# A change to a kernel

A Trainium2 kernel in raw Bass. Each change is traced through the code before it is run; then its result is given, and at the end why.

## The inputs

From the reference program:

~~~python
D_MODEL = 1024
BATCH = 1
SEQ = 512
DEPTH = 2
EPS = 1e-6
DA_HEADS = 8
DA_QK_DIM = 64
DA_V_DIM = 2 * DA_QK_DIM
DA_WIDTH = DA_HEADS * DA_V_DIM
Q_BLOCK = 128
ML_HEADS = 4
ML_QK_DIM = 128
ML_V_DIM = 256
ML_WIDTH = ML_HEADS * ML_V_DIM
ML_CHUNK = 128
CONV_WIDTH = 4
SG_GROUPS = 8
SG_CHUNK = 128
SG_WIDTH = 2 * D_MODEL
SG_GROUP_DIM = SG_WIDTH // SG_GROUPS
EVEN_SIZES = (
    DA_HEADS * 2 * DA_QK_DIM,
    DA_HEADS * 2 * DA_QK_DIM,
    DA_WIDTH,
    DA_WIDTH,
    2 * ML_HEADS * ML_QK_DIM,
    ML_WIDTH,
    ML_HEADS,
    ML_HEADS,
    ML_WIDTH,
    ML_WIDTH,
)
EVEN_IN = sum(EVEN_SIZES)
ODD_SIZES = (SG_WIDTH, SG_WIDTH, SG_WIDTH)
ODD_IN = sum(ODD_SIZES)
DEPTH_2 = 1
N_META = 16
CONV_WIDTH_2 = 3
D_CONV = D_MODEL
CONV_GROUPS = 16
SB_HEAD_DIM = 64
SB_HEADS = 16
D_ATTN = SB_HEADS * SB_HEAD_DIM
N_BRANCH = 2
D_IN = 3 * D_CONV + 3 * D_ATTN + N_BRANCH * D_MODEL
D_FF = 2816
RMS_EPS = 1e-6
_drawn_inputs = setup_inputs
def setup_inputs(seed=0):
    out = dict(first_inputs(seed))
    for name, value in second_inputs(seed + 1).items():
        if name != "x":
            out[name + "_2"] = value
    return out
def setup_inputs(seed=0):
    import zlib
    import numpy as np
    out = dict(_drawn_inputs(seed))
    spreads = {}
    factors = {'l0_b_igate': 64.0,
     'l0_conv_b': 3.16,
     'l0_lambda_q2': 5.565,
     'l0_lambda_k2': 27.493,
     'b_gate_2': 8.0,
     'l0_lambda_q1': 64.0,
     'l0_lambda_k1': 64.0}
    for name, (base, spread) in spreads.items():
        noise = np.random.default_rng([zlib.crc32(name.encode()), seed]).standard_normal(out[name].shape)
        drawn = base * np.exp(spread * noise) if base else spread * noise
        out[name] = __import__('jax').numpy.asarray(drawn.astype(out[name].dtype))
    for name, factor in factors.items():
        out[name] = (out[name] * factor).astype(out[name].dtype)
    return out
~~~

## The kernel

This version passes the check below. Parts that the changes do not touch are left out, as marked.

~~~python
import math
from contextlib import ExitStack
import concourse.bass as bass
from concourse import mybir
ALU = mybir.AluOpType
ACT = mybir.ActivationFunctionType
F32 = mybir.dt.float32
F32R = mybir.dt.float32r
BF16 = mybir.dt.bfloat16
AX_X = mybir.AxisListType.X
P = 128
EPS = 1e-6
# ... lines 13 to 43 left out
):
    _, T, D = x.shape
    KD = D // P
    NT = T // P
# ... lines 48 to 52 left out
    QD = l0_lambda_q1.shape[0]
    HD = D // (2 * QD)
    HM = l0_b_igate.shape[0]
# ... lines 56 to 61 left out
    GROWS = 32 + HM
    MAP = [slice(c * QD, (c + 1) * QD) for c in range(2)]
# ... lines 64 to 88 left out
    for r, rows in enumerate(ROWS):
        at = 0
# ... lines 91 to 95 left out
    with ExitStack() as ctx:
        def sem(name):
            return ctx.enter_context(nc.semaphore(name))
        def sems(stage, names):
            return {n: sem(f"{stage}_{n}") for n in names.split()}
# ... lines 101 to 117 left out
        ones = sb(const, "ones", [P, P])
# ... lines 119 to 161 left out
        A = region(2 * KD * TA * 4)
# ... lines 163 to 189 left out
        r_nm = sb(b_, "r_nm", [GROWS, T], F32R)
        r_iw = sb(b_, "r_iw", [GROWS, T], F32R)
        r_mt = sb(again(A, (2 * KD - 1) * T * 4), "r_mt", [GROWS, T], F32R)
# ... lines 193 to 196 left out
        g_nm = sb(a_, "g_nm", [HM, T])
        g_iw = sb(a_, "g_iw", [HM, T])
        g_mt = sb(a_, "g_mt", [HM, T])
# ... lines 200 to 222 left out
        kl = [sb(r, f"kl{i}", [P, 2, T], F32R) for i, r in enumerate((a_, w_))]
        ysb = sb(again(W, 224352 - 187488), "ysb", [P, T])
        w_ = again(W)
        def turns(*tensors):
            at, ends, made = w_[1], [], []
# ... lines 228 to 291 left out
        s_vt = sb(w_, "s_vt", [P, 2, NT, P])
        s_vm = sb(w_, "s_vm", [2 * NM, NP, P])
        s_vmp = sb(w_, "s_vmp", [P, 2, P])
# ... lines 295 to 306 left out
        s_aT = sb(w_, "s_aT", [P, 2, NT, P])
        s_aTm = sb(w_, "s_aTm", [P, P])
# ... lines 309 to 330 left out
        oo, aux = oa[:, 0:1, :], oa[:, 1:2, :]
# ... lines 332 to 335 left out
        x_in = [sem(f"x_in{t}") for t in range(NT)]
        raw_in = [sem(f"raw_in{s}") for s in range(NSLOT)]
        hi_done = sem("hi_done")
        lo_done = sem("lo_done")
# ... lines 340 to 346 stand in the diff
        DA = sems("diff", "qhi khi qk v vturned vtok tanh zs scores nmax exp probs turned probsT pv square o mean power "
                          "scaled oturned y yhi ylo")
        ML = sems("mlstm", "conv_in conv silu_t qk v vturned vtok kturned ktok rows spread dmask enm products weights "
                           "update state den num tanh_o h square sums mean power diag spread_r tanh_z zs y yhi "
                           "ylo")
        SV = sems("spatial", "loaded masked turned half gelu sums mean power")
        SU = sems("gating", "gelu tanh z scaled mixed y yhi ylo")
        MX = sems("mix", "half q k v b c x g conv vturned vtok z log w a turned probsT pv o ychi yclo pc "
                         "meta_step ahi alo pa mhi mlo")
        GATE_STEP = {name: i + 1 for i, name in enumerate("f log rows weights turned columns".split())}
        LAM_STEP = {name: i + 1 for i, name in enumerate("dots products exp lam".split())}
        META_STEP = {name: i + 1 for i, name in enumerate(
            "even scores logs weights probs turned probsT values out".split())}
        HL = sems("halo", "step")
        SETUP_META = {name: i + 1 for i, name in enumerate("square power scaled turned rounded split".split())}
        HALO_STEP = {name: i + 1 for i, name in enumerate(
            "part kept whole added turned square1 sum1 mean1 power1 square2 sum2 mean2 power2 split".split())}
        FF = sems("ffn", "half u conv gelu y yhi ylo")
# ... lines 365 to 372 left out
        HN, FN = TA // 2, TF // 2
# ... lines 374 to 384 left out
        def column(name, k=0):
            r, at = col[name]
            return cols[r][:, bass.ds(at + k, 1)]
# ... lines 388 to 444 left out
        def _(pool):
            for m in (ident, ident_b, mask_le, mask_lt, mask_ge, mask_meta):
                pool.memset(m[:], 0.0)
            zeros = pool.memset(own_head[:], 1.0)
            zeros.then_inc(S["zeros"], 1)
            pool.wait_ge(S["zeros"], 1)
# ... lines 451 to 463 left out
            pool.affine_select(out=own_head[:, QD:P], in_=own_head[:, QD:P], compare_op=ALU.is_ge, fill=0.0, base=-NM,
                               pattern=[[0, QD]], channel_multiplier=1).then_inc(S["consts"], 1)
            for r in (1, 2):
                for name, src in ROWS[r]:
                    a = col[name][1]
                    pool.dma_start(vrow[a:a + src.shape[0], r, :], src).then_inc(S["rows_in"], 16)
            pool.dma_start(mt[:, :], meta_tokens_2).then_inc(S["meta_in"], 16)
            pool.dma_start(gmeta[:, :], g_pre_mix_2[0].partition_broadcast(NM)).then_inc(S["meta_in"], 16)
# ... lines 472 to 475 left out
            def row_power(ready, n, dst, src, done):
                pool.wait_ge(ready, n)
                rows, width = src.shape
                eps(pool.tensor_scalar(src, src, EPS, None, ALU.add))
                pool.tensor_tensor(dst, src, half[0:rows, 0:width], ALU.pow).then_inc(done, 1)
            def power1(q, t):
                row_power(N["summed"], NT * (q - 1) + t + 1, n_rs[:, t:t + 1], n_ms[:, t:t + 1], N["power1"])
            def power2(q, t):
                row_power(N["squared"], NT * q + t + 1, n_rs[:, NT + t:NT + t + 1], n_ms[:, NT + t:NT + t + 1],
                          N["power2"])
            pool.wait_ge(S["ones"], 1)
# ... lines 487 to 492 stand in the diff
                power(ML["mean"], ML["power"], i + 1)
            for t in range(NT):
                power1(1, t)
                power2(1, t)
# ... lines 497 to 515 left out
            row_power(HL["step"], HALO_STEP["mean1"], hl_rs[:, 0, :], hl_ms[:, 0, :], HL["step"])
            power1(3, 2)
            row_power(HL["step"], HALO_STEP["mean2"], hl_rs[:, 1, :], hl_ms[:, 1, :], HL["step"])
# ... lines 519 to 524 left out
        def _(act):
# ... lines 526 to 553 left out
            def round_row(q, t):
                act.wait_ge(N["turned"], NT * q + t + 1)
# ... lines 556 to 560 left out
            act.wait_ge(S["ones"], 1)
# ... lines 562 to 568 left out
            for j, v in enumerate((l0_lambda_q1, l0_lambda_k1, l0_lambda_q2, l0_lambda_k2)):
                act.dma_start(lamv[:, j, :], v.rearrange("(a d) -> a d", a=1)).then_inc(S["first_in"], 16)
            round_row(0, 2)
            round_row(0, 3)
            for name, src in ROWS[0]:
                a = col[name][1]
                act.dma_start(vrow[a:a + src.shape[0], 0, :], src).then_inc(S["first_in"], 16)
            for j, v in enumerate((l0_b_igate, l0_b_fgate)):
                act.dma_start(bif[:, j:j + 1], v.rearrange("(d a) -> d a", a=1)).then_inc(S["first_in"], 16)
            split(G_0 + 2)
            act.wait_ge(S["meta_in"], 32)
            act.activation(squares0[0:NM, :], mt[:], ACT.Square, scale=D ** -0.5,
                           accum_out=m_ms[:, 0:1]).then_inc(S["meta_step"], 1)
            split(G_0 + AHEAD)
            finished(G_0)
            act.activation(gate[:], pj[0:2 * HM, 0, :], ACT.Copy).then_inc(G["copied"], 1)
            act.wait_ge(G["copied"], 1)
            act.dma_start(gf[:], gate[HM:2 * HM, :]).then_inc(G["moved_f"], 16)
            act.wait_ge(S["meta_step"], SETUP_META["turned"])
            act.activation(x_hi[:, :, 0:NM], rb[:, 0, 0:KD * NM].rearrange("p (k t) -> p k t", k=KD),
                           ACT.Copy).then_inc(S["meta_step"], 1)
            def gate_steps(b):
                if b == 1:
                    act.wait_ge(G["step"], GATE_STEP["f"])
                    link(act.activation(gt[:], gf[:], ACT.Abs))
                    link(act.activation(gt[:], gt[:], ACT.Exp, scale=-1.0))
                    act.activation(gt[:], gt[:], ACT.Ln, bias=1.0).then_inc(G["step"], 1)
                if b == 3:
                    act.wait_ge(G["step"], GATE_STEP["rows"])
# ... lines 598 to 603 left out
                    ins.then_inc(G["step"], 1)
# ... lines 605 to 611 left out
            def square_o(hd):
                act.wait_ge(DA["pv"], (hd + 1) * NT)
                for t in range(NT):
                    at = slice(t * P, (t + 1) * P)
# ... lines 616 to 620 left out
            def head(hd, par, prev=True, prev2=True):
                for b in range(4):
# ... lines 623 to 650 left out
                    if not prev and b == 1:
                        act.wait_ge(S["lam_step"], LAM_STEP["products"])
                        act.activation(lame[:], aux[:, 0, 8:10], ACT.Exp).then_inc(S["lam_step"], 1)
# ... lines 654 to 660 left out
            def taken(b):
                finished(M_0 + b)
                src = pj[:, (M_0 + b) % 2, :]
                if b < 2:
                    act.activation(m_cvin0[:, b, KW - 1:KW - 1 + T], src, ACT.Copy).then_inc(ML["conv_in"], 1)
# ... lines 666 to 699 left out
            act.activation(o_sb[:], oo[:, 0, :], ACT.Copy).then_inc(DA["o"], 1)
# ... lines 701 to 705 left out
            act.activation(m_enm0[:], oo[:, 0, :], ACT.Exp, scale=-1.0).then_inc(ML["enm"], 1)
# ... lines 707 to 724 left out
            def ml_head(hd):
# ... lines 726 to 732 left out
                act.activation(m_cvin[:, 0, KW - 1:KW - 1 + T], bk(0), ACT.Copy).then_inc(ML["conv_in"], 1)
# ... lines 734 to 858 left out
            def weights(pr, d):
                n, j = (d + 1) * P, pr * NT + d
                act.wait_ge(MX["w"], j + 1)
                need(act, MX["turned"], j)
                act.activation(s_am[:], s_e[:, :, 0:NM], ACT.Exp)
                act.activation(s_a[:, :, 0:n], s_e[:, :, NM:NM + n], ACT.Exp).then_inc(MX["a"], 1)
            def take(t, p, par, hf, first, src=None):
# ... lines 866 to 872 left out
                elif t == 2:
# ... lines 874 to 876 left out
                    at = slice(NM + hf * FN, NM + (hf + 1) * FN)
# ... lines 878 to 1054 left out
        def _(pe):
# ... lines 1056 to 1094 left out
            def part(n, dst, hi, lo, tok, done=None, start=True):
                slot, _ = weight_slot(n, 0, 0)
                pe.wait_ge(lo_done, n + NSLOT + 1)
                for k in range(KD):
                    pe.matmul(dst, w_hi[:, slot, k, :], hi[:, k, tok], start=(start and k == 0), stop=False,
                              skip_group_check=True)
                    pe.matmul(dst, w_hi[:, slot, k, :], lo[:, k, tok], start=False, stop=False,
                              skip_group_check=True)
                    ins = pe.matmul(dst, w_lo[:, slot, k, :], hi[:, k, tok], start=False, stop=(k == KD - 1),
                                    skip_group_check=True)
# ... lines 1105 to 1184 left out
            def scores(hd, qt, par):
                j, n = hd * NT + qt, (qt + 1) * P
                q, k, lo, new = qs[par], km[par], kl[par], slice(qt * P, (qt + 1) * P)
# ... lines 1188 to 1190 left out
                for c in range(2):
                    pe.matmul(zz[:, c, 0:n], q[:, c, new], k[:, c, 0:n], start=True, stop=False, skip_group_check=True)
                    pe.matmul(zz[:, c, 0:n], q[:, c, new], lo[:, c, 0:n], start=False, stop=False,
                              skip_group_check=True)
                for c in range(2):
                    ins = pe.matmul(zz[:, c, qt * P:n], ident_b[:], mask_le[:], start=False, stop=True,
                                    skip_group_check=True)
# ... lines 1198 to 1313 left out
            for c in range(NT):
                ins = pe.matmul(zz[:, 0, c * P:(c + 1) * P], ident_b[:], mask_ge[:], start=False, stop=(c == NT - 1),
                                skip_group_check=True)
# ... lines 1317 to 1330 left out
            pe.matmul(tt[:, 0, :], m_sel0[:], r_iw[:], start=True, stop=True).then_inc(ML["spread"], 1)
            pe.wait_ge(DA["o"], HD)
            pe.matmul(oo[:, 0, :], m_sel0[:], r_mt[:], start=True, stop=True).then_inc(ML["spread"], 1)
# ... lines 1334 to 1336 left out
            for c, dst in enumerate((zz, tt, oo)):
                if c == 1:
                    pe.wait_ge(ML["weights"], 2)
# ... lines 1340 to 1358 left out
            for c in range(1, NT):
                ch = slice(c * P, (c + 1) * P)
                ins = pe.matmul(zz[:, 1, ch], m_c0[:, c - 1, P:2 * P], m_qw[:, 0, ch], start=False, stop=(c == NT - 1),
                                skip_group_check=True)
# ... lines 1363 to 1376 left out
            def ml_head(hd):
# ... lines 1378 to 1394 left out
                pe.wait_ge(ML["conv_in"], hd * 2 + 1)
                proj(2)
                pe.wait_ge(ML["rows"], hd + 1)
                pe.matmul(tt[:, 0, :], m_sel[:], r_iw[:], start=True, stop=True).then_inc(ML["spread"], 1)
                pe.matmul(oo[:, 0, :], m_sel[:], r_mt[:], start=True, stop=True).then_inc(ML["spread"], 1)
                pe.matmul(zz[:, 0, :], m_sel[:], r_nm[:], start=True, stop=True)
                for c in range(NT):
                    ins = pe.matmul(zz[:, 0, c * P:(c + 1) * P], ident_b[:], mask_ge[:], start=False, stop=(c == NT - 1),
                                    skip_group_check=True)
                ins.then_inc(ML["spread"], 1)
                pe.wait_ge(ML["conv_in"], hd * 2 + 2)
# ... lines 1406 to 1417 left out
                pe.wait_ge(ML["weights"], hd * 2 + 2)
# ... lines 1419 to 1479 left out
            ins.then_inc(SV["turned"], 1)
            for b, dst in enumerate((oo, aux)):
                ins = pe.matmul(dst[:, 0, :], ones[0:1, :], brow[:, b * NT:(b + 1) * NT, :], start=True, stop=True)
            ins.then_inc(SV["turned"], 1)
# ... lines 1484 to 1510 left out
            def halves(n, it, per, half_done, hi, lo, at, width, free, ready=None, middle=None):
                if ready:
                    for hf in range(2):
                        free(hf)
                    toks = [slice(at + hf * width, at + (hf + 1) * width) for hf in range(2)]
                    abreast(ready, [(n, pj[:, hf, 0:width], hi, lo, toks[hf], tile_done if hf else half_done)
# ... lines 1517 to 1520 left out
                for hf in range(2):
# ... lines 1522 to 1524 left out
                    tok = slice(at + hf * width, at + (hf + 1) * width)
                    dst = pj[:, hf, 0:width]
                    for k in range(KD):
                        pe.matmul(dst, w_hi[:, slot, k, :], hi[:, k, tok], start=(k == 0), stop=False)
                        pe.matmul(dst, w_hi[:, slot, k, :], lo[:, k, tok], start=False, stop=False)
                        ins = pe.matmul(dst, w_lo[:, slot, k, :], hi[:, k, tok], start=False, stop=(k == KD - 1))
                    ins.then_inc(tile_done if hf else half_done, 1)
            def pair_scores(pr, d, par):
# ... lines 1533 to 1535 left out
                rows = [slice(c * QD, (c + 1) * QD) for c in range(2)]
# ... lines 1537 to 1540 left out
                for c, r in enumerate(rows):
                    pe.matmul(zz[:, c, 0:meta + n], s_q[r, par, q0:q0 + P], s_k[r, par, NM - meta:NM + n],
                              start=True, stop=False, skip_group_check=True)
                if d == NT - 2:
                    for c, r in enumerate(rows):
                        pe.matmul(zz[:, c, NM + n:2 * NM + n], s_q[r, par, q0 + P:q0 + 2 * P], s_k[r, par, 0:NM],
                                  start=False, stop=False, skip_group_check=True)
                for c in range(2):
                    ins = pe.matmul(zz[:, c, meta + d * P:meta + n], ident_b[:], mask_lt[:], start=False, stop=True,
                                    skip_group_check=True)
                ins.then_inc(MX["z"], 1)
            def turn_pair(pr, d):
# ... lines 1553 to 1558 left out
                        ins = pe.transpose(tr[:, c, k * P:(k + 1) * P], s_a[:, c, k * P:(k + 1) * P], ident[:])
                ins.then_inc(MX["turned"], 1)
            def pair_values(pr, d, par):
                j, at = pr * NT + d, slice(d * P, (d + 1) * P)
                pe.wait_ge(MX["probsT"], j + 1)
# ... lines 1564 to 1576 stand in the diff
                    if hf:
                        pe.wait_ge(*x_ready(2, NT - 1))
                    for t in range(NSLOT):
                        if hf and t >= 2:
                            pe.wait_ge(MX["q" if t == 2 else "v"], 1)
                        at, width = (0, FN) if t in (1, 2) else (A0, HN)
                        part(P_0 + t, FIRST_BANKS[t][hf][:, 0:width], x_hi, x_lo,
                             slice(at + hf * width, at + (hf + 1) * width), tile_done if hf else MX["half"])
# ... lines 1585 to 1589 left out
            def pair(p, par, prev=True, prev2=True, first=False):
                for t in range(8):
# ... lines 1592 to 1611 left out
                        if t == 0:
                            first_four(turn_v)
                    else:
                        at, width = (0, FN) if t in (1, 2) else (A0, HN)
# ... lines 1616 to 1621 stand in the diff
                            turn_pair(p - 2, NT - 1)
                        if t and prev:
# ... lines 1624 to 1634 stand in the diff
                    if odd:
                        pe.wait_ge(MX["meta_step"], META_STEP["even"])
                    else:
                        pe.wait_ge(MX["vtok"], NP)
                        pe.matmul(aux[0:MA, 0, 0:HS * NM], ident_b[0:MA, 0:MA],
                                  mask_meta[:].unsqueeze(1).to_broadcast([MA, HS, NM]), start=True, stop=True)
                    for hh, p, r in heads[odd::2]:
                        ins = pe.matmul(aux[0:MA, 0, hh * NM:(hh + 1) * NM], s_qm[r, p, :], s_km[r, p, :],
                                        start=False, stop=(hh == HS - 1), skip_group_check=True)
                    ins.then_inc(MX["meta_step"], 1)
                if t == 2:
                    pe.wait_ge(MX["meta_step"], META_STEP["probs"])
# ... lines 1647 to 1649 left out
                    ins.then_inc(MX["meta_step"], 1)
                if t == 3:
                    pe.wait_ge(MX["meta_step"], META_STEP["probsT"])
# ... lines 1653 to 1655 left out
                    ins.then_inc(MX["meta_step"], 1)
# ... lines 1657 to 1660 left out
            def branch(t):
                def free(hf):
                    if t:
                        pe.wait_ge(MX["pc"], 2 * t - 1 + hf)
                    else:
                        pe.wait_ge(MX["g"], 4 * NP - 1 + hf)
# ... lines 1667 to 1672 stand in the diff
            branch(1)
            pair_scores(p, 0, 1)
            pe.wait_ge(MX["meta_step"], META_STEP["weights"])
            turn_pair(p - 1, NT - 1)
            branch(2)
            pair_values(p - 1, NT - 1, 0)
# ... lines 1679 to 1683 left out
            pair_values(p, 0, 1)
            branch(4)
            pair_scores(p, 2, 1)
            pe.wait_ge(MX["meta_step"], META_STEP["out"])
            turn_pair(p, 1)
            branch(5)
            pair_values(p, 1, 1)
# ... lines 1691 to 1694 left out
            pair_values(p, 2, 1)
            def items(n, dst, ks, half_done=None):
                slot, _ = weight_slot(n, 0, 0)
                pe.wait_ge(lo_done, n + NSLOT + 1)
                for k in ks:
                    pe.wait_ge(MX["alo"], k + 1)
                    for hf in range(2):
                        to, tok = dst[:, hf, 0:HN], slice(hf * HN, (hf + 1) * HN)
                        pe.matmul(to, w_hi[:, slot, k, :], a_hi[:, k, tok], start=(k == 0), stop=False,
                                  skip_group_check=True)
                        pe.matmul(to, w_hi[:, slot, k, :], a_lo[:, k, tok], start=False, stop=False,
                                  skip_group_check=True)
                        ins = pe.matmul(to, w_lo[:, slot, k, :], a_hi[:, k, tok], start=False, stop=(k == KD - 1),
                                        skip_group_check=True)
# ... lines 1709 to 1716 left out
            pair_values(p, NT - 1, 1)
# ... lines 1718 to 1727 left out
            def halo(n, pair):
                for j in range(NSLOT):
                    slot, _ = weight_slot(n + j, 0, 0)
                    k = n + j - W_0
                    for nh in range(2):
                        w = slice(nh * (KD // 2), (nh + 1) * (KD // 2))
                        pe.matmul(pair[0:2 * MA, nh, :], mcat[:, k, :], w_hi[:, slot, w, :], start=(j == 0), stop=False,
                                  skip_group_check=True)
                        ins = pe.matmul(pair[0:MA, nh, :], mcat[:, k, 0:MA], w_lo[:, slot, w, :], start=False,
                                        stop=(j == NSLOT - 1), skip_group_check=True)
                ins.then_inc(HL["step"], 1)
# ... lines 1739 to 1743 left out
            def halo_turn():
                pe.wait_ge(N["gained"], 2 * NT + 2)
                pe.wait_ge(HL["step"], HALO_STEP["added"])
                for k in range(KD):
                    ins = pe.matmul(oa[:, 0, 2 * KD * MA + k * MA:2 * KD * MA + (k + 1) * MA],
                                    hl_t[:, k * P:(k + 1) * P], sel8[:], start=True, stop=True, skip_group_check=True)
                ins.then_inc(HL["step"], 1)
            def halo_sum(n):
                pe.wait_ge(HL["step"], HALO_STEP[f"square{n + 1}"])
                pe.matmul(oa[:, 0, n * KD * MA:(n + 1) * KD * MA], ones[:], hl_s[:].rearrange("p k t -> p (k t)"),
                          start=True, stop=True, skip_group_check=True).then_inc(HL["step"], 1)
            def w_turn(t):
                if t == 1:
                    pe.wait_ge(HL["step"], HALO_STEP["mean2"])
                turn_row(3, t)
            def w_free(t):
                if t == 2:
                    pe.wait_ge(MX["pa"], 3 * KD)
                if t == 3:
                    pe.wait_ge(HL["step"], HALO_STEP["kept"])
# ... lines 1764 to 1768 left out
            def first_ups():
                pe.wait_ge(*x_ready(3, 1))
                pe.wait_ge(HL["step"], HALO_STEP["split"])
# ... lines 1772 to 1797 left out
            project(N_0, KF, 4, f_hi, f_lo, n_free, lambda k: pe.wait_ge(FF["ylo"], k + 1), at=lambda k: k % NSLOT)
        @block.vector
        def _(dve):
# ... lines 1801 to 1804 left out
            dve.memset(half[:], -0.5).then_inc(S["ones"], 1)
# ... lines 1806 to 1836 left out
            def diagonals(hi, lo, done):
                link(dve.tensor_copy(rs_hi[:], rstd[:, 0:NT]))
                link(dve.tensor_tensor(rs_lo[:], rstd[:, 0:NT], rs_hi[:].bitcast(F32), ALU.subtract))
                for dst, r in ((hi, rs_hi), (lo, rs_lo)):
# ... lines 1841 to 1854 left out
            dve.wait_ge(S["meta_in"], 32)
            dve.wait_ge(S["meta_step"], SETUP_META["power"])
            dve.scalar_tensor_tensor(xmeta[:], mt[:], m_ms[:, 1:2], gmeta[:], ALU.mult,
                                     ALU.mult).then_inc(S["meta_step"], 1)
            split(G_0 + AHEAD)
            dve.wait_ge(S["turned"], 1)
            for r, n in enumerate(nrows):
                ins = dve.tensor_copy(cols[r][:], tt[:, 0, r * P:r * P + n])
            ins.then_inc(S["copied"], 1)
            for j in range(2):
                link(dve.tensor_tensor(lamp[:, j, :], lamv[:, 2 * j, :], lamv[:, 2 * j + 1, :], ALU.mult))
            dve.tensor_reduce(lamd[:], lamp[:], AX_X, ALU.add).then_inc(S["lam_step"], 1)
            dve.wait_ge(S["copied"], 1)
# ... lines 1868 to 1874 left out
            dve.wait_ge(S["meta_step"], SETUP_META["rounded"])
            raw_meta = rb[:, 0, KD * NM:2 * KD * NM].rearrange("p (k t) -> p k t", k=KD)
            dve.tensor_copy(hmf[:], raw_meta[:, :, A0:NM])
            dve.tensor_tensor(x_lo[:, :, 0:NM], rb[:, 0, 0:KD * NM].rearrange("p (k t) -> p k t", k=KD),
                              x_hi[:, :, 0:NM].bitcast(F32), ALU.subtract).then_inc(S["meta_step"], 1)
            def gate_steps(b):
                if b == 0:
                    dve.wait_ge(G["copied"], 1)
                    dve.tensor_scalar(gi[:], gate[0:HM, :], bif[:, 0:1], None, ALU.add)
                    dve.wait_ge(G["moved_f"], 16)
                    dve.tensor_scalar(gf[:], gf[:], bif[:, 1:2], None, ALU.add).then_inc(G["step"], 1)
                if b == 2:
                    dve.wait_ge(G["step"], GATE_STEP["log"])
# ... lines 1888 to 1894 left out
                    for c in range(NT):
                        ch, end = slice(c * P, (c + 1) * P), slice((c + 1) * P - 1, (c + 1) * P)
                        link(dve.tensor_tensor_scan(gm[:, ch], ga[:, ch], ga[:, ch], mprev[:, c:c + 1], ALU.max, ALU.max))
                        link(dve.tensor_tensor(mprev[:, c + 1:c + 2], gb[:, end], gm[:, end], ALU.add))
# ... lines 1899 to 1905 stand in the diff
                dve.wait_ge(G["step"], GATE_STEP["turned"])
                dve.tensor_copy(acol[:], aux[:, 0, 0:NT * HM].rearrange("p (c m) -> p c m", c=NT))
                dve.tensor_copy(wcol[:], aux[:, 0, NT * HM:2 * NT * HM].rearrange("p (c m) -> p c m",
                                                                                  c=NT)).then_inc(G["step"], 1)
# ... lines 1910 to 1916 left out
            def combine(hd, qt):
# ... lines 1918 to 1922 left out
                need(dve, DA["turned"], j)
                dve.scalar_tensor_tensor(pa[:, 0:n], pr[:, 0, 0:n], linv[:, 0:1], pr[:, 1, 0:n], ALU.mult,
                                         ALU.subtract).then_inc(DA["probs"], 1)
            def copy_turned(hd, qt):
                j = hd * NT + qt
                dve.wait_ge(DA["turned"], j + 1)
                need(dve, DA["pv"], j)
                dve.tensor_copy(paT[:, 0:qt + 1, :].rearrange("p a b -> p (a b)"),
                                tt[:, 0, 0:(qt + 1) * P]).then_inc(DA["probsT"], 1)
            def rest_q(hd, par):
                q = qs[par]
                dve.wait_ge(DA["qhi"], hd + 1)
                for c in range(2):
                    ins = dve.tensor_tensor(q[MAP[1 - c], c, :], pj[MAP[c], D_0 % 2, :], q[MAP[c], c, :].bitcast(F32),
                                            ALU.subtract)
                ins.then_inc(DA["qk"], 1)
            def rest_k(hd, par):
                dve.wait_ge(DA["khi"], hd + 1)
                for c, r in enumerate(MAP):
                    ins = dve.tensor_tensor(kl[par][r, c, :], pj[r, (D_0 + 1) % 2, :], km[par][r, c, :].bitcast(F32),
# ... lines 1943 to 1954 left out
            def copy_o_mean(hd, copied=False):
                dve.wait_ge(DA["square"], hd + 1)
                dve.tensor_scalar(ms[:, 0:NT], o_ms[:], 1.0 / P, EPS, ALU.mult, ALU.add).then_inc(DA["mean"], 1)
                if not copied:
                    dve.tensor_copy(o_sb[:], oo[:, 0, :]).then_inc(DA["o"], 1)
# ... lines 1960 to 1967 left out
            def head(hd, par, prev=True, prev2=True):
                for b in range(4):
# ... lines 1970 to 1985 left out
                    if b == 1:
                        rest_q(hd, par)
                    if b == 2:
                        rest_k(hd, par)
# ... lines 1990 to 1999 stand in the diff
                        output(hd - 2, par)
                    if b == 3 and prev:
                        maxima(hd - 1, NT - 1)
                    if b == 3 and prev2:
                        rest_output(hd - 2)
                    if b == 3:
                        dve.wait_ge(DA["vturned"], hd + 1)
# ... lines 2007 to 2017 stand in the diff
            dve.wait_ge(S["lam_step"], LAM_STEP["lam"])
            head(1, 1, prev2=False)
            with dve.Fori(0, HD // 2 - 1) as i:
                link.loop(i, 2 * 4 * 4)
# ... lines 2022 to 2031 left out
            dve.tensor_tensor(m_sel0[:], ident[0:GROWS, 0:1].to_broadcast([GROWS, P]),
                              ident[0:GROWS, 32:33].to_broadcast([GROWS, P]), ALU.add).then_inc(ML["rows"], 1)
# ... lines 2034 to 2066 left out
            def conv(hd, c):
                blk = hd + c * HM
                dve.wait_ge(ML["conv_in"], hd * 2 + (c + 1))
# ... lines 2070 to 2082 left out
            def ml_weight_inter(hd, spread):
# ... lines 2084 to 2086 left out
                dve.scalar_tensor_tensor(m_qw[:, 0, :], m_qT[:], 0.5 * QSCALE, tt[:, 0, :], ALU.mult,
                                         ALU.mult).then_inc(ML["weights"], 1)
            def ml_weight_inner(hd, kd):
                dve.wait_ge(ML["products"], hd + 1)
                dve.wait_ge(ML["dmask"], hd + 1)
                dve.scalar_tensor_tensor(m_qw[:, 1, :], zz[:, 1, :], 0.25 * QSCALE,
                                         kd[:, 1].rearrange("p a b -> p (a b)"), ALU.mult,
                                         ALU.mult).then_inc(ML["weights"], 1)
# ... lines 2095 to 2130 left out
            def ml_head(hd):
# ... lines 2132 to 2134 left out
                dve.tensor_tensor(m_sel[:], ident[0:GROWS, bass.ds(hd, 1)].to_broadcast([GROWS, P]),
                                  ident[0:GROWS, bass.ds(hd + 32, 1)].to_broadcast([GROWS, P]),
                                  ALU.add).then_inc(ML["rows"], 1)
# ... lines 2138 to 2242 left out
            dve.wait_ge(SV["turned"], 1)
            dve.tensor_copy(wspT[:].rearrange("p g t -> p (g t)"), zz[:].rearrange("p b n -> p (b n)"))
            dve.wait_ge(SV["turned"], 2)
# ... lines 2246 to 2301 left out
            def weights(pr, d, middle=None, late=None):
                n, j = (d + 1) * P, pr * NT + d
                m = NM + n
                dve.wait_ge(MX["log"], j + 1)
                if d == NT - 2:
                    dve.tensor_copy(s_zm[:], zz[:, :, m:m + NM])
                if d < NT - 1:
                    parts = [(s_e[:, :, 0:m], zz[:, :, 0:m])]
                else:
                    parts = [(s_e[:, :, NM:m], zz[:, :, 0:n]), (s_e[:, :, 0:NM], s_zm[:])]
                for e, z in parts:
                    ins = dve.scalar_tensor_tensor(e, z, 0.0, e, ALU.max, ALU.add)
                link(ins)
                if middle:
                    middle()
                for c in range(2):
                    back = s_e[:, c, 0:m][:, ::-1]
                    ins = dve.tensor_tensor_scan(back, back, back, 0.0, ALU.add, ALU.max)
                link(ins)
                if late:
                    late()
                for e, z in parts:
                    ins = dve.tensor_tensor(e, z, e, ALU.subtract)
                ins.then_inc(MX["w"], 1)
            def copy_turned(pr, d):
                j = pr * NT + d
                dve.wait_ge(MX["turned"], j + 1)
                need(dve, MX["pv"], j)
                dve.tensor_copy(s_aTm[0:2 * NM, :], aux[0:2 * NM, 0, 512 - P:512])
                dve.tensor_copy(s_aT[:, :, 0:d + 1, :].rearrange("p c a b -> p c (a b)"),
                                tr[:, :, 0:(d + 1) * P]).then_inc(MX["probsT"], 1)
            def copy_o(pr):
                dve.wait_ge(MX["pv"], pr * NT + NT)
                dve.tensor_copy(oT[:, bass.ds(pr, 1), MA:TA], oo[:, 0:1, :]).then_inc(MX["o"], 1)
# ... lines 2336 to 2339 left out
            def meta_queries(t):
                if t == 1:
                    dve.wait_ge(MX["meta_step"], META_STEP["logs"])
# ... lines 2343 to 2348 left out
                    dve.tensor_tensor(s_me[:], mz, s_me[:], ALU.subtract).then_inc(MX["meta_step"], 1)
                if t == 3:
                    dve.wait_ge(MX["meta_step"], META_STEP["turned"])
                    dve.tensor_copy(s_mT[:], aux[0:2 * NM, 0, 0:NP * MA]).then_inc(MX["meta_step"], 1)
                if t == 4:
                    dve.wait_ge(MX["meta_step"], META_STEP["values"])
                    dve.tensor_copy(oT[:, :, 0:MA], aux[:, 0, 0:NP * MA].rearrange("p (a b) -> p a b",
                                                                                 a=NP)).then_inc(MX["meta_step"], 1)
            def pair(p, par, prev=True, prev2=True, first=False, last=False):
                for t in range(8):
                    if t == 1 and prev2:
# ... lines 2360 to 2366 stand in the diff
                    if t == 2:
                        dve.wait_ge(MX["q"], p * 2 + 1)
                        dve.wait_ge(MX["k"], p * 2 + 1)
                        dve.tensor_copy(s_qm[:, bass.ds(p, 1), :], s_q[:, par:par + 1, 0:MA])
                        dve.tensor_copy(s_km[:, bass.ds(p, 1), :], s_k[:, par:par + 1, 0:NM])
                    if t == 3:
                        dve.wait_ge(MX["vturned"], p + 1)
                        if first:
                            dve.memset(s_vmp[:], 0.0)
                            link(dve.memset(s_aTm[:], 0.0))
                        if prev2:
                            dve.wait_ge(MX["pv"], (p - 1) * NT)
                        dve.tensor_tensor(s_vmp[0:2 * NM, par, :], rb[0:2 * NM, 0, 0:P], own_head[:], ALU.mult)
                        dve.tensor_tensor(s_vm[:, bass.ds(p, 1), :], rb[0:2 * NM, 0:1, 0:P], own_head[:].unsqueeze(1),
# ... lines 2381 to 2387 stand in the diff
                            else:
# ... lines 2389 to 2396 stand in the diff
                        weights(p - 1, t // 2)
                    if t == 6:
                        dve.wait_ge(MX["x"], p * 2 + 2)
                        link(dve.tensor_scalar(cv[:], cx[:, KW2 - 1:KW2 - 1 + TA], column("cw2", p + (KW2 - 1) * KD), None,
                                               ALU.mult))
# ... lines 2402 to 2443 left out
            weights(p, 0)
# ... lines 2445 to 2452 left out
            weights(p, 1)
# ... lines 2454 to 2461 left out
            weights(p, 2)
# ... lines 2463 to 2470 left out
            weights(p, NT - 1, middle=lambda: branch_half(7, 1))
# ... lines 2472 to 2498 left out
            def halo_square(step):
                dve.scalar_tensor_tensor(hl_s[:], hl_y[:], 1.0 / D, hl_y[:], ALU.mult, ALU.mult).then_inc(HL["step"], 1)
            def halo_mean(n):
                dve.wait_ge(HL["step"], HALO_STEP[f"sum{n + 1}"])
                dve.tensor_reduce(hl_ms[:, n, :], oa[:, 0, n * KD * MA:(n + 1) * KD * MA].rearrange(
                    "p (k t) -> p t k", t=MA), AX_X, ALU.add).then_inc(HL["step"], 1)
            def halo_part():
                dve.wait_ge(HL["step"], HALO_STEP["part"])
                dve.tensor_copy(hl_t[:], tr[0:2 * MA].rearrange("p b n -> p (b n)")).then_inc(HL["step"], 1)
            def halo_whole():
                dve.wait_ge(HL["step"], HALO_STEP["whole"])
                dve.tensor_tensor(hl_t[:], hl_t[:], zz[0:2 * MA].rearrange("p b n -> p (b n)"),
                                  ALU.add).then_inc(HL["step"], 1)
            def halo_turned():
                dve.wait_ge(HL["step"], HALO_STEP["turned"])
# ... lines 2514 to 2516 left out
            def halo_residual():
                dve.wait_ge(HL["step"], HALO_STEP["power1"])
# ... lines 2519 to 2522 left out
            def halo_split():
                dve.wait_ge(HL["step"], HALO_STEP["power2"])
# ... lines 2525 to 2528 left out
                dve.tensor_tensor(x_lo[:, :, A0:NM], hl_g[:], x_hi[:, :, A0:NM].bitcast(F32),
                                  ALU.subtract).then_inc(HL["step"], 1)
# ... lines 2531 to 2642 left out
~~~

## The check

Each version is built for the chip and then run in the instruction-level simulator with its race detector on. The run must end, and the outputs must be finite and agree with the reference within bounds. A version can fail by a data race, a semaphore race, a deadlock, NaN or inf, wrong values, a read of memory that it has not written, or a refusal by the build. The simulator fills memory that was never written with NaN and refuses most reads of bytes that still belong to an earlier tile.

## Change 1, to the kernel above

~~~diff
--- before.py
+++ after.py
@@ -340,7 +340,7 @@
         tile_done = sem("tile_done")
         act_chain = sem("act_chain")
         dve_chain = sem("dve_chain")
-        S = sems("setup", "rows_in first_in meta_in zeros consts ones turned copied lam_step meta_step")
+        S = sems("setup", "rows_in first_in meta_in zeros consts ones turned copied lam_step meta_step blank")
         N = sems("norm", "done summed power1 gained residual squared power2 scaled turned rounded split eps")
         gains_in = [sem(f"gains_in{q}") for q in range(5)]
         G = sems("gates", "copied moved_f step")
@@ -487,6 +487,12 @@
             for t in range(NT):
                 power2(0, t)
             row_power(S["meta_step"], SETUP_META["square"], m_ms[:, 1:2], m_ms[:, 0:1], S["meta_step"])
+            for lo in kl:
+                for c in range(2):
+                    pool.memset(lo[MAP[1 - c], c, :].bitcast(F32), 0.0)
+            for r in (r_iw, r_mt, r_nm):
+                ins = pool.memset(r[:].bitcast(F32), 0.0)
+            ins.then_inc(S["blank"], 1)
             with pool.Fori(0, HD) as i:
                 power(DA["mean"], DA["power"], i + 1)
             with pool.Fori(0, HM) as i:
@@ -1564,13 +1570,13 @@
                 if d == 0:
                     pe.wait_ge(MX["vtok"], pr + 1)
                     need(pe, MX["o"], pr)
+                pe.matmul(oo[:, 0, at], s_vmp[:, par, :], s_aTm[:], start=True, stop=False, skip_group_check=True)
                 for k in range(d + 1):
                     for c in range(2):
                         r = slice(c * QD, (c + 1) * QD)
-                        pe.matmul(oo[r, 0, at], s_vt[:, par, k, r], s_aT[:, c, k, :], start=(k == 0), stop=False,
-                                  skip_group_check=True)
-                pe.matmul(oo[:, 0, at], s_vmp[:, par, :], s_aTm[:], start=False, stop=True,
-                          skip_group_check=True).then_inc(MX["pv"], 1)
+                        ins = pe.matmul(oo[r, 0, at], s_vt[:, par, k, r], s_aT[:, c, k, :], start=False, stop=(k == d),
+                                        skip_group_check=True)
+                ins.then_inc(MX["pv"], 1)
             def first_four(turn_v):
                 pe.wait_ge(*x_ready(2, 1))
                 for hf in range(2):
@@ -1616,6 +1622,10 @@
                         halves(P_0 + t, p, 8, MX["half"], x_hi, x_lo, at, width, free,
                                middle=turn_v if t == 3 else None)
                     if t % 2 == 0:
+                        if t < 4 and prev2:
+                            pair_values(p - 2, NT - 2 + t // 2, par)
+                        if t >= 4 and prev:
+                            pair_values(p - 1, t // 2 - 2, 1 - par)
                         if prev:
                             pair_scores(p - 1, t // 2, 1 - par)
                         if t == 0 and prev2:
@@ -1624,11 +1634,6 @@
                             if t == 4:
                                 pe.wait_ge(MX["vtok"], p + 1)
                             turn_pair(p - 1, t // 2 - 1)
-                    else:
-                        if t == 1 and prev2:
-                            pair_values(p - 2, NT - 1, par)
-                        if t > 1 and prev:
-                            pair_values(p - 1, t // 2 - 1, 1 - par)
             def meta_queries(t, odd=None):
                 heads = [(hh, hh // 2, slice(hh % 2 * QD, (hh % 2 + 1) * QD)) for hh in range(HS)]
                 if t == 0:
@@ -1667,6 +1672,7 @@
                 ready = None if t else (lambda k: pe.wait_ge(MX["yclo"], k + 1))
                 halves(C_0 + t, 0, 0, MX["half"], c_hi, c_lo, 0, HN, free, ready=ready)
             p = NP - 1
+            pair_values(p - 1, NT - 2, 0)
             meta_queries(0, 0)
             branch(0)
             meta_queries(0, 1)
@@ -1899,7 +1905,6 @@
                     dve.tensor_scalar(g_nm[:], gm[:], -1.0, None, ALU.mult)
                     dve.tensor_tensor(g_mt[:], gb[:], gm[:], ALU.add).then_inc(G["step"], 1)
             def gate_rows(r, row):
-                link(dve.memset(r[:].bitcast(F32), 0.0))
                 link(dve.tensor_copy(r[0:HM, :], row[:]))
                 link(dve.tensor_tensor(r[32:GROWS, :], row[:], r[0:HM, :].bitcast(F32), ALU.subtract))
             def gate_columns():
@@ -1990,10 +1995,9 @@
                     split(D_0 + b + AHEAD, hd, 4)
                     if not prev:
                         gate_steps(b)
-                    if b < 3 and prev and not prev2:
-                        if b == 0:
-                            dve.wait_ge(G["step"], GATE_STEP["weights"])
-                        gate_rows(*((r_iw, g_iw), (r_mt, g_mt), (r_nm, g_nm))[b])
+                    if b == 0 and prev and not prev2:
+                        dve.wait_ge(G["step"], GATE_STEP["weights"])
+                        gate_rows(r_iw, g_iw)
                     if b == 2 and prev2:
                         copy_o_mean(hd - 2)
                     if b == 3 and prev2:
@@ -2007,11 +2011,10 @@
                         if prev2:
                             dve.wait_ge(DA["pv"], (hd - 1) * NT)
                         dve.tensor_copy(vtok[:, par].rearrange("p a b -> p (a b)"), aux[:, 0, :]).then_inc(DA["vtok"], 1)
-            for lo in kl:
-                for c in range(2):
-                    ins = dve.memset(lo[MAP[1 - c], c, :].bitcast(F32), 0.0)
-            link(ins)
+            dve.wait_ge(S["blank"], 1)
             head(0, 0, prev=False, prev2=False)
+            gate_rows(r_mt, g_mt)
+            gate_rows(r_nm, g_nm)
             dve.wait_ge(S["lam_step"], LAM_STEP["exp"])
             dve.scalar_tensor_tensor(lam[:], lame[:, 0:1], LAM_INIT, lame[:, 1:2], ALU.add,
                                      ALU.subtract).then_inc(S["lam_step"], 1)
@@ -2360,7 +2363,7 @@
                         copy_turned(p - 2, NT - 1)
                     if t > 1 and t % 2 and prev:
                         copy_turned(p - 1, t // 2 - 1)
-                    if t == 2 and prev2:
+                    if t == 3 and prev2:
                         copy_o(p - 2)
                     if not first or t:
                         split(P_0 + t + AHEAD, p, 8)
@@ -2381,7 +2384,7 @@
                                           ALU.mult)
                         dve.tensor_copy(s_vt[:, par].rearrange("p a b -> p (a b)"), aux[:, 0, :]).then_inc(MX["vtok"], 1)
                     if t == 5:
-                        for hf in range(2):
+                        def conv_in(hf):
                             dve.wait_ge(MX["c"], p * 2 + (hf + 1))
                             if hf == 0:
                                 dve.wait_ge(MX["half"], p * 8 + 6)
@@ -2389,8 +2392,11 @@
                                 finished(P_0 + 5, p, 8)
                             dve.tensor_tensor(cx[:, KW2 - 1 + hf * HN:KW2 - 1 + (hf + 1) * HN], cc[:, HALF[hf]],
                                               pj[:, hf, 0:HN], ALU.mult).then_inc(MX["x"], 1)
-                            if prev and hf == 0:
-                                weights(p - 1, t // 2)
+                        conv_in(0)
+                        if prev:
+                            weights(p - 1, t // 2, late=lambda: conv_in(1))
+                        else:
+                            conv_in(1)
                     elif t == 7 and last:
                         weights(p - 1, NT - 1, middle=rest_conv, late=lambda: branch_gates(0))
                     elif t % 2 and prev:
~~~

### Trace

1. Hunks in order.
   - Semaphore `S["blank"]` is added.
   - Pool zeroes the off-map halves of both `kl` tensors and all of `r_iw`, `r_mt` and `r_nm`, then increments `blank`.
   - PE `pair_values` puts the `s_vmp`/`s_aTm` matmul first, in bank `oo`.
   - PE `pair` issues the value products in even trips, and the tail gains `pair_values(p - 1, NT - 2, 0)`.
   - DVE `gate_rows` loses its memset, and `gate_rows(r_mt...)` and `gate_rows(r_nm...)` move to just after head 0.
   - The DVE `kl` memsets become `dve.wait_ge(S["blank"], 1)`.
   - `copy_o` moves from t=2 to t=3.
   - At t=5 the second conv half becomes the `late` callback of `weights`.

2. `blank`: the only increment is on the last Pool memset (`r_nm`), and the only wait is for 1. Seven memsets run (4 on `kl`, 3 on rows). Does one increment cover all seven? The Trainium skill (GPSIMD reference) says an instruction completes only when all eight cores are done, and each core takes its own share in order. When `r_nm` is complete on every core, every core has therefore left the earlier memsets. No Pool memset reads another's output. `r_nm` has `GROWS = 32 + HM = 36` rows, so cores 3 to 7 have no share in it; the skill says idle cores still send a dummy request, in queue order. Covered.

3. Could Pool fail to reach the memsets before DVE waits? They follow `row_power(S["meta_step"], SETUP_META["square"], ...)`. That wait is met by ACT's `squares0` instruction, and DVE's own setup already waits for `SETUP_META["power"]` from this same Pool step. Pool never waits there for head 0. No cycle.

4. Who writes each byte of `kl` before PE reads it? Pool writes `lo[MAP[1 - c], c, :]`, and DVE `rest_k` writes `kl[par][r, c, :]` with `r = MAP[c]`. Together they cover 128 partitions for c=0 and 1. `rest_k` comes after the `blank` wait in program order, and PE reaches the scores through `DA["qk"]`. Covered. Rows: `r[0:HM]` and `r[32:GROWS]` are DVE's, rows 4 to 31 keep Pool's zeros, and every DVE row write follows the `blank` wait. PE reads after `ML["rows"]`.

5. Could the earlier memsets hit live setup bytes? `r_mt` sits at byte 15*2048 = 30720 of region A, `r_nm` and `r_iw` lie in `b_`, and `kl` lies in `a_` and `w_`. The allocations sharing those bytes are left out. Old code wrote `kl` only after DVE's setup and the rows only in head 1, so an overlap with a setup or gate temporary would be a race. The printed lines show none. This stays open as a risk.

6. `gate_rows(r_mt, g_mt)` after head 0: are the sources ready? `g_nm` and `g_mt` are DVE's own results in `gate_steps(2)`, that is in head 0 at b=2. `g_iw` needs `GATE_STEP["weights"]`, and its call keeps that wait in head 1 at b=0. The Trainium skill (VectorE page) warns that back-to-back same-engine read after write can be stale, and that one intervening op or a semaphore removes it. Between lie `rest_k` with its `khi` wait, the b=3 `split`, and the `vturned` wait with the `vtok` copy. The inside of `split` is left out, so a formal semaphore edge cannot be read, but the accesses are far from adjacent. Within `gate_rows`, both instructions are linked, so the subtract reads a completed `r[0:HM]`.

7. Do the removed links disturb counts? `link.loop(i, 2 * 4 * 4)` covers only the rolled heads with `prev2`, where `gate_rows` never ran. `weights` keeps its two links, and `conv_in` has none. The count per trip is unchanged.

8. `pair_values` accumulation. The first matmul writes all 128 partitions of 128 columns with `start=True`. By the Trainium skill (PSUM page), bits of the whole bank in those quadrants clear while data of other columns stays. The later matmuls on rows 0:64 and 64:128 use `start=False` on columns whose bits are now set, so they add. For d=3 the columns of d=0..2 are finished and keep their data. The increment is on k=d, c=1, the last issued; matmuls complete in program order. `s_aTm` is filled before `probsT`, which PE waits for first, and its other rows come from the first-pair memset. Sound.

9. Schedule of values. For pair p: t=0 gives (p-2, 2), t=2 gives (p-2, 3), t=4 gives (p-1, 0), t=6 gives (p-1, 1). Parity: p-2 shares `par`, p-1 uses `1 - par`. First trips: pair 0 issues none; pair 1 issues (0,0) and (0,1); pair 2 issues (0,2) and (0,3). Last: pair 7 ends with (6,1), the new tail line gives (6,2) with parity 0, then the old (6,3). Each index appears once, in order, so `pv` counts stay right.

10. Handshake with DVE, middle trip p=4. PE t=0: values (2,2), then turn (2,3). DVE t=1: `copy_turned(2,3)` waits `turned` 12 and `pv` 11, both supplied at PE t=0. PE t=2: values (2,3) wait `probsT` 12, supplied; `pv` becomes 12. PE then turns (3,0). DVE t=3: `copy_turned(3,0)` needs `pv` 12; `copy_o(2)` waits 12; the `s_vmp`/`s_vt` overwrite waits `(p - 1) * NT` = 12. PE t=4: values (3,0) wait `vtok` 4 and `MX["o"]` 3, and `copy_o(2)` is the third. No circular wait. Had `copy_o` stayed at t=2, DVE would wait there before t=3, so its move fits.

11. Does `turn_pair` still follow the copy that frees `tr`? Each turn is now preceded on PE by the value product that waited for the preceding copy: at t=2, values (p-2,3) before turn (p-1,0); in the tail, (6,2) before turn (6,3). The `aux` write of `turn_v` at t=3 came before any t=3 value product in old code too, so its guard did not come from the moved call; the guard lines are left out.

12. `conv_in(1)` as `late`: DVE waits for `MX["c"]` 2p+2 and the finish of item 5 before incrementing `w` for (p-1, 2). Could either need that `w`? PE uses its exponentials in turn (p-1,2) at t=6, after item 5. ACT's `weights(p-1, 2)` waits for `w`; if ACT placed that wait before taking the last `c` half, it would hang. Yet DVE already waits for `log` of (p-1,2), which ACT makes from scores issued after item 4. ACT's exact order is left out, and no cycle appears. The final subtraction reads `s_e` behind the linked scan, and `cx`, `cc` and `pj` are other tensors. `conv_in` is called within its own trip, so late binding of names is harmless.

13. Weighing: the value reorder, bank `oo` and the counts close. The riskiest new access is Pool's early zeroing of overlaid memory. Its readers are closed by `dve.wait_ge(S["blank"], 1)`, but its earlier occupants are not printed; a race there ranks first among possible faults, then the unseen ACT order at t=5. The forecast is that the version passes.

Verdict before the run: it passes the check (chance of passing: 68 in 100).

### Result

The version failed with a data race.

~~~text
RaceCondition: Single-core race (core 0)
READ(g_mt_119) without proper synchronization with prior op WRITE(g_mt_119) which is DVE instruction #58, but this READ is only synchronized with DVE instructions through #56.
Prior Instruction I-12552 : DVE TensorTensor out=[dt.float32@g_mt_119_set:[[512, 4], [1, 512]]] in=[dt.float32@gb_123_set:[[512, 4], [1, 512]], dt.float32@gm_125_set:[[512, 4], [1, 512]]] op=AluOpType.add  update:S[gates_step]++1
Current Instruction I-12557 : DVE TensorCopy out=[dt.float32r@r_mt_113_set:[[512, 4], [1, 512]]] in=[dt.float32@g_mt_119_set:[[512, 4], [1, 512]]]  update:S[dve_chain]++1
~~~

## Trying a fix

The message says DVE instruction I-12557, the first copy in `gate_rows(r_mt, g_mt)`, reads `g_mt` with DVE seen only through #56. The write of `g_mt` is DVE #58, the add in `gate_steps(2)`, whose `G["step"]` increment is the "rows" count, 3. The change moved this call ahead of head 1, where `dve.wait_ge(G["step"], GATE_STEP["weights"])` used to precede all three calls; only `r_iw` kept that wait. Program order and distance, on which step 6 leaned, give no edge. `g_nm`, written just before `g_mt` on DVE, has the same slip. One wait for "rows" ahead of both calls covers both sources. A wait for "weights" would also do, but would hold DVE for an ACT result that neither copy reads.

~~~diff
--- before.py
+++ after.py
@@ -2014,4 +2014,5 @@
             dve.wait_ge(S["blank"], 1)
             head(0, 0, prev=False, prev2=False)
+            dve.wait_ge(G["step"], GATE_STEP["rows"])
             gate_rows(r_mt, g_mt)
             gate_rows(r_nm, g_nm)
~~~

Count 3 is made of the steps "f" and "log" and DVE's own add, all issued or awaited before this point, so the wait cannot hang. ACT raises the count to 4 only after waiting for 3, so that increment is ordered after the counted ones. No count or space changes. What remains is a second fault that this race hid, in the reordered value products, the late conv half or the overlaid row memory; that outweighs any risk of the new line. Chance of passing: 77 in 100.

The patched version passed the check.

The run confirms that one wait on "rows" closes the reported race and that no other fault stops this version; it was not run on a chip. The patch cures the fault by supplying the missing edge, and the moved calls and every other hunk stay. The try's sentence that `g_nm` has the same slip is not borne out: no message names it, and its read comes after the linked instructions of `gate_rows(r_mt, g_mt)`. The body of `link` is left out, but if it waits for the instruction that it is given, as step 6 takes it to, it orders that read after the write of `g_nm`, since it waits for a DVE instruction that follows that write. The value reorder and the late conv half passed only as part of the whole. A wait for "weights" there was not tried.

## Why change 1 failed

The deciding rule, from the message, is that program order on DVE does not synchronize a read after a write. Before the change, the wait for `GATE_STEP["weights"]`, which is 4, stood before all three `gate_rows` calls and so also covered the increment that brings the count to 3. The VectorE page that step 6 cites agrees that a semaphore is called for, but measured that one intervening DVE op removes the stale read. Here at least the `vtok` copy at b=3 intervenes.

The trace in hindsight. Step 6 went wrong. It asked whether the sources are ready and noted that "a formal semaphore edge cannot be read, but the accesses are far from adjacent". It then closed on distance, although the check needs an edge. Part of the distance was also miscounted: in each trip of `head`, the `if b == 2` call of `rest_k` stands before `split` and `gate_steps(b)`, so `rest_k` runs before the write of `g_mt` and does not lie between the write and the read.

A wait inside the left-out `split` at b=3 for a DVE instruction later than the write could have given an edge, but the message, with DVE seen only through #56, shows that none did. The write of `g_mt` itself signals `G["step"]` alone, and the diff shows that the wait for 4 on that semaphore now comes in head 1, after the new reads. Step 6 treated that wait as belonging to `g_iw` alone. It missed that 4 is above 3, so the same line had protected `g_mt` and `g_nm`.

Step 13 then ranked Pool's early zeroing as the riskiest access and left this read out. That overlay worry was not borne out: the patched version keeps the Pool memsets and passes.

To carry over. When a change moves a same-engine read ahead of a semaphore wait, find an increment carried by the producing DVE instruction or by a later compute instruction on DVE (not a nop), and check that a wait for its count, or an explicit drain after the write, still precedes the read; intervening ops do not satisfy the race detector.
